# A change to a kernel

A Trainium2 kernel in raw Bass. Each change is traced through the code before it is run; then its result is given, and at the end why.

## The inputs

From the reference program:

~~~python
D_MODEL = 1024
BATCH = 1
SEQ = 1024
DEPTH = 2
DEC_BATCH = 8
DEC_SEQ = 16
PAST_LEN = 256
CHUNK = 64
META = 16
N_HEADS = 16
HEAD_DIM = 64
N_KV_A = 2
WINDOW = 128
WIN_CHUNKS = WINDOW // CHUNK
N_KV_B = 1
N_IDX_HEADS = 8
IDX_DIM = 64
TOPK_MAX = 256
Q_BLOCK = 128
D_FF = 2816
CONV_W = 3
NUM_BUCKETS = 32
MAX_DISTANCE = 128
EPS = 1e-6
N_A = (DEPTH + 1) // 2
N_B = DEPTH // 2
QKV_A = (N_HEADS + 2 * N_KV_A) * HEAD_DIM
QKV_B = (N_HEADS + 2 * N_KV_B) * HEAD_DIM
IN_B = QKV_B + N_IDX_HEADS * IDX_DIM + IDX_DIM + N_IDX_HEADS
SPLIT_B = (N_HEADS * HEAD_DIM, (N_HEADS + N_KV_B) * HEAD_DIM, QKV_B,
           QKV_B + N_IDX_HEADS * IDX_DIM, QKV_B + N_IDX_HEADS * IDX_DIM + IDX_DIM)
kernel_name = "hybrid_swa_sink_dsa_convffn_stream_step"
_drawn_inputs = setup_inputs
def setup_inputs(seed: int = 0) -> dict:
    key = jax.random.key(seed)
    ks = jax.random.split(key, 32)
    f32 = jnp.float32
    nbuf = min(WINDOW, PAST_LEN)
    def nrm(k, shape, scale=1.0):
        return jax.random.normal(k, shape, f32) * scale
    return {
        "x_prompt": nrm(ks[0], (BATCH, SEQ, D_MODEL)),
        "x_sample": nrm(ks[1], (DEC_BATCH, DEC_SEQ, D_MODEL)),
        "cache_meta_k_a": nrm(ks[2], (N_A, DEC_BATCH, META, N_KV_A, HEAD_DIM)),
        "cache_meta_v_a": nrm(ks[3], (N_A, DEC_BATCH, META, N_KV_A, HEAD_DIM)),
        "cache_win_k_a": nrm(ks[4], (N_A, DEC_BATCH, nbuf, N_KV_A, HEAD_DIM)),
        "cache_win_v_a": nrm(ks[5], (N_A, DEC_BATCH, nbuf, N_KV_A, HEAD_DIM)),
        "cache_meta_k_b": nrm(ks[6], (N_B, DEC_BATCH, META, N_KV_B, HEAD_DIM)),
        "cache_meta_v_b": nrm(ks[7], (N_B, DEC_BATCH, META, N_KV_B, HEAD_DIM)),
        "cache_k_b": nrm(ks[8], (N_B, DEC_BATCH, PAST_LEN, N_KV_B, HEAD_DIM)),
        "cache_v_b": nrm(ks[9], (N_B, DEC_BATCH, PAST_LEN, N_KV_B, HEAD_DIM)),
        "cache_kidx_b": nrm(ks[10], (N_B, DEC_BATCH, PAST_LEN, IDX_DIM)),
        "state_conv": nrm(ks[11], (DEPTH, DEC_BATCH, CONV_W - 1, D_FF)),
        "meta_tokens": nrm(ks[12], (META, D_MODEL)),
        "rpe_table": nrm(ks[13], (NUM_BUCKETS, N_HEADS), 0.5),
        "g_attn": 1.0 + nrm(ks[14], (DEPTH, D_MODEL), 0.01),
        "g_ffn": 1.0 + nrm(ks[15], (DEPTH, D_MODEL), 0.01),
        "g_final": 1.0 + nrm(ks[16], (D_MODEL,), 0.01),
        "w_qkv_a": nrm(ks[17], (N_A, D_MODEL, QKV_A), D_MODEL ** -0.5),
        "sinks_a": nrm(ks[18], (N_A, N_HEADS), 0.5),
        "w_o_a": nrm(ks[19], (N_A, N_HEADS * HEAD_DIM, D_MODEL), (N_HEADS * HEAD_DIM) ** -0.5),
        "w_in_b": nrm(ks[20], (N_B, D_MODEL, IN_B), D_MODEL ** -0.5),
        "w_o_b": nrm(ks[21], (N_B, N_HEADS * HEAD_DIM, D_MODEL), (N_HEADS * HEAD_DIM) ** -0.5),
        "w_gate": nrm(ks[22], (DEPTH, D_MODEL, D_FF), D_MODEL ** -0.5),
        "w_up": nrm(ks[23], (DEPTH, D_MODEL, D_FF), D_MODEL ** -0.5),
        "conv_w": nrm(ks[24], (DEPTH, CONV_W, D_FF), CONV_W ** -0.5),
        "conv_b": nrm(ks[25], (DEPTH, D_FF), 0.01),
        "w_down": nrm(ks[26], (DEPTH, D_FF, D_MODEL), D_FF ** -0.5),
    }
def setup_inputs(seed=0):
    import zlib
    import numpy as np
    out = dict(_drawn_inputs(seed))
    spreads = {}
    factors = {'g_attn': 2.943, 'g_ffn': 2.876, 'g_final': 5.714, 'sinks_a': 7.798, 'conv_b': 3.336}
    for name, (base, spread) in spreads.items():
        noise = np.random.default_rng([zlib.crc32(name.encode()), seed]).standard_normal(out[name].shape)
        drawn = base * np.exp(spread * noise) if base else spread * noise
        out[name] = __import__('jax').numpy.asarray(drawn.astype(out[name].dtype))
    for name, factor in factors.items():
        out[name] = (out[name] * factor).astype(out[name].dtype)
    return out
~~~

## The kernel

This version passes the check below. Parts that the changes do not touch are left out, as marked.

~~~python
from contextlib import ExitStack
import numpy as np
import concourse.bass as bass
from concourse import mybir
F32 = mybir.dt.float32
F32R = mybir.dt.float32r
I32 = mybir.dt.int32
I16 = mybir.dt.int16
U16 = mybir.dt.uint16
BF16 = mybir.dt.bfloat16
ALU = mybir.AluOpType
ACT = mybir.ActivationFunctionType
P = 128
# ... lines 14 to 23 left out
KV_A = 2
# ... lines 25 to 78 left out
def build(nc, a, out):
    with ExitStack() as ctx:
        def sem(name):
            return ctx.enter_context(nc.semaphore(name))
        def sb(name, shape, dt=F32, at=None):
            return (at or ctx).enter_context(nc.sbuf_tensor(name, shape, dt))
        def region(size, *layouts):
            got = {}
            for layout in layouts:
                with ExitStack() as st:
                    used = 0
                    for name, shape, dt in layout:
# ... lines 91 to 94 left out
                        t = st.enter_context(nc.sbuf_tensor(name, shape, dt))
# ... lines 96 to 103 left out
        ident = sb("ident", [P, P])
# ... lines 105 to 128 left out
        hreg = region(
# ... lines 130 to 134 left out
            [("skip_scm", [P, SCW], F32), ("skip_m01", [P, 416], F32), ("skip_sc_s", [P, 288], F32),
             ("low_keep", [P, 9, P], F32), ("kvtok", [P, 10, P], F32),
# ... lines 137 to 142 left out
        h = hreg["h"]
# ... lines 144 to 174 left out
             ("to_stream", [P, DEC_BATCH, P], F32), ("kit_s", [P, 2, PAST], F32), ("wi_rows", [P, DEC_BATCH], F32)],
        )
        q, OH = x3["q"], x3["oh"]
        x4 = region(
            4 * (3 * T + 1024) + 96,
            [("ga", [P, GA], F32), ("ac", [P, GA], F32), ("gb", [P, T], F32)],
            [("sq0", [P, T], F32), ("sq1", [P, T], F32), ("acc", [P, T], F32)],
            [("skip_t0", [P, T], F32), ("skip_t1", [P, T], F32), ("skip_t2", [P, T], F32), ("brow", [HEADS, FLEN], F32)],
            [("kt0", [P, T], F32), ("kt1", [P, T], F32), ("vf", [P, T], F32),
             ("kts_a", [P, 2, 320], F32), ("sbias_a", [P, 2, 160], F32)],
            [("skip_k", [P, 2 * T], F32), ("pta_v", [P, 2, 512], F32), ("skip_v1", [P, T - 1024], F32), ("pta_s", [P, 512], F32)],
            [("ptb_x", [P, 2, 512], F32), ("skip_p1", [P, T - 1024], F32), ("skip_kt", [P, T], F32), ("xb2", [P, XBW], F32)],
            [("kit", [P, T], F32), ("kt2", [P, T], F32), ("ki_old", [P, 4, 2, P], F32),
             ("ki_spare", [P, T - 1024], F32), ("rl1", [P, 1024], F32)],
            [("skip_k0", [P, T], F32), ("kit2", [P, T], F32)],
            [("kts_b", [P, 2, 288], F32), ("sbias_b", [P, 2, 288], F32),
             ("skip1", [P, 3 * T - 1152], F32), ("to_rows", [P, DEC_BATCH, P], F32)],
        )
        def psum(name, shape, at=None):
            return (at or ctx).enter_context(nc.psum_tensor(name, shape, F32))
        with ExitStack() as st:
            far = [psum(f"ps_far{i}", [P, 1024], st) for i in range(2)]
            near = psum("ps_near", [P, 512], st)
# ... lines 198 to 203 stand in the diff
        ident_in = sem("identity_in")
        gains_in = sem("gains_in")
        x_in = [sem(f"x_in{i}") for i in range(10)]
        dve_setup = sem("dve_setup")
        pe_tr = sem("pe_transposed")
        tr_out = [sem("tr_out_dve"), sem("tr_out_act")]
        w_raw = [sem("w_raw_in0"), sem("w_raw_in1")]
        w_hi_done = sem("w_hi_done")
        w_split = sem("w_split")
        mm_done = sem("gemm_done")
        evac = [sem("gemm_out0"), sem("gemm_out1")]
        xh_done = sem("x_hi_done")
        xl_done = sem("x_lo_done")
        sq_done = sem("square_done")
        acc_done = sem("squares_added")
        ss_done = sem("square_mean_done")
        ss_out = sem("square_mean_root_out")
        r_done = sem("rms_scale_done")
        rs_out = sem("final_roots_out")
        bias_out = sem("bias_rows_out")
        stores = sem("stores")
        chunks = []
        def w_cols(w, c0, n):
# ... lines 227 to 393 left out
        def pt_slot(layer, j):
# ... lines 395 to 398 left out
            return hreg["ptb_a"][:, k, :] if k < 2 else hreg["ptb_b"][:, k - 2, :] if k < 5 else x4["ptb_x"][:, k - 5, :]
# ... lines 400 to 448 left out
        srch = sem("search_step")
# ... lines 450 to 523 left out
        def take_probs(eng, copy, s, units, pt, who, unit0):
            n = s["n"]
            for i, (g, i0, blocks) in enumerate(s["t"]):
# ... lines 527 to 532 left out
                bank, dst = tb[g % 2], pt(n - 1)
# ... lines 534 to 550 left out
        def pre_take_a(eng, copy, g, b, n, is_dve=False):
# ... lines 552 to 556 left out
            copy(x4["kts_a"][:, b % 2, :], tb[g % 2][:, 0:320]).then_inc(tr_out[g % 2], 1)
# ... lines 558 to 566 left out
        def ffn_act(act, copy, l, j0):
            def tile(F, u, i, jd):
                wait_at(act, conv_step, 3 * F + 3, 6, i)
                ac = x4["ac"]
                act.activation(ac[:, 0:GA - 2], ac[:, 0:GA - 2], ACT.Gelu_apprx_tanh).then_inc(gel_done, 1)
                wait_at(act, prod_done, F + 1, 2, i)
# ... lines 573 to 581 left out
        def ffn_dve(dve, l, j0):
# ... lines 583 to 587 left out
            def at_f(F, i):
                f = F - F0 if i is None else 2 * i + (F - F0)
                return slice(f, f + 1) if i is None else bass.ds(f, 1)
            def gate_take(F, u, j, i):
                cc = convc[u]
                wait_at(dve, conv_step, 3 * F, 6, i)
                dve.tensor_copy(cc[:], convT[:, l, at_f(F, i), :].rearrange("p a n -> p (a n)")).then_inc(cc_done, 1)
                wait_at(dve, mm_done, j + 1, 12, i)
                src = ps[j % 2]
                dve.tensor_tensor(ga[:, 2:2 + 2 * CH].rearrange("p (c n) -> p c n", c=2), src[:, 0:2, 0:CH],
                                  R[:, 0:2 * CH].rearrange("p (c n) -> p c n", c=2), ALU.mult)
                dve.tensor_tensor(ga[:, 2 + 2 * CH:2 + MAIN], src[:, 2, 0:MAIN - 2 * CH], Rm, ALU.mult)
                dve.tensor_tensor(gs[:, :, 2:], src[:, 2, MAIN - 2 * CH:MAIN - 2 * CH + SAMPLE]
                                  .rearrange("p (b t) -> p b t", b=DEC_BATCH), Rs, ALU.mult).then_inc(evac[j % 2], 1)
            def tap_first(F, u, j, i):
                cc, fs = convc[u], at_f(F, i)
                wait_at(dve, cc_done, 2 * F + 1, 4, i)
                dve.tensor_copy(gs[:, :, 0:2], cc[:, 0:16].rearrange("p (b w) -> p b w", b=DEC_BATCH)).then_inc(cc_done, 1)
                wait_at(dve, evac[j % 2], j // 2 + 1, 6, i)
                wait_at(dve, cc_done, 2 * F + 2, 4, i)
                dve.tensor_copy(cs[:, fs, 0:2], ga[:, MAIN:MAIN + 2].unsqueeze(1))
                dve.tensor_copy(cs[:, fs, 2:18].rearrange("p a (b w) -> p (a b) w", w=2), gs[:, :, DEC_SEQ:])
                dve.tensor_scalar(x4["ac"][:, 0:GA - 2], ga[:, 0:GA - 2], cc[:, 16:17], cc[:, 19:20],
                                  ALU.mult, ALU.add).then_inc(conv_step, 1)
            def tap_next(F, u, w, i):
                cc, ac = convc[u], x4["ac"][:, 0:GA - 2]
                wait_at(dve, conv_step, 3 * F + w, 6, i)
                dve.scalar_tensor_tensor(ac, ga[:, w:w + GA - 2], cc[:, 16 + w:17 + w], ac, ALU.mult, ALU.add).then_inc(conv_step, 1)
            def gate(F, u, j, i):
                gate_take(F, u, j, i)
                tap_first(F, u, j, i)
                tap_next(F, u, 1, i)
                tap_next(F, u, 2, i)
            def up(F, u, j, i):
                wait_at(dve, gul_done, F, 2, i)
                wait_at(dve, mm_done, j + 1, 12, i)
                dve.tensor_tensor(c3(gb[:]), pse(j), c3(R[:]), ALU.mult).then_inc(evac[j % 2], 1)
                wait_at(dve, evac[j % 2], j // 2 + 1, 6, i)
                wait_at(dve, gel_done, F + 1, 2, i)
                ac = x4["ac"]
                dve.tensor_tensor(gb[:, 0:MAIN], gb[:, 0:MAIN], ac[:, 0:MAIN], ALU.mult)
                acs = ac[:, 2 + MAIN:GA].rearrange("p (b w) -> p b w", b=DEC_BATCH)[:, :, 0:DEC_SEQ]
                gv = gb[:, MAIN:MAIN + SAMPLE].rearrange("p (b t) -> p b t", b=DEC_BATCH)
                dve.tensor_tensor(gv, gv, acs, ALU.mult).then_inc(prod_done, 1)
                wait_at(dve, guh_done, F + 1, 2, i)
                dve.tensor_tensor(x3["gu_lo"][:, u, :], gb[:], x3["gu_hi"][:, u, :].bitcast(F32),
                                  ALU.subtract).then_inc(gul_done, 1)
# ... lines 635 to 655 left out
        def take_ctx(eng, copy, g0, who):
            for gi in range(6):
                g = g0 + gi
                if g % 2 != who:
                    continue
                n = min(4, FT - 4 * gi) * P
                eng.wait_ge(pe_tr, g + 1)
                copy(x3["ctx_rows"][:, 4 * gi * P:4 * gi * P + n], tb[g % 2][0:18, 0:n]).then_inc(tr_out[g % 2], 1)
# ... lines 664 to 692 left out
        def search_cols(c):
            if c < 6:
                o = sc_off[c + 2]
                return hreg["scm"][:, o + META:o + width_b(c + 2)]
            return hreg["sc_s"][:, 0:PAST + DEC_SEQ]
        def high_half(c):
            return search_cols(c).bitcast(I16)[:, 1::2]
        def low_half(c):
            return search_cols(c).bitcast(U16)[:, 0::2]
        def low_kept(c):
            n = search_cols(c).shape[1]
            if c < 4:
                o = sum(P * (i + 3) for i in range(c))
                return hreg["low_keep"][:].rearrange("p a n -> p (a n)").bitcast(U16)[:, o:o + n]
            if c < 6:
                o = 1024 * (5 - c)
                return x4["ki_old"][:].rearrange("p b a n -> p (b a n)").bitcast(U16)[:, o:o + n]
            return x4["ki_spare"][:].bitcast(U16)[:, 0:n]
        S1, S2 = 15, 16
        CAND = {"sign": 1, "high": 2, "above": 3 + S1, "low": 4 + S1}
        COUNTS = {"sign": 0, "high": 1, "above": 1 + S1, "low": 2 + S1}
# ... lines 714 to 717 left out
        candm = small[:, 28:35]
        def rl(n):
            return hreg["rl0"] if n % 2 == 0 else x4["rl1"]
        def mask_b(t):
            if t < 2:
                return hreg["m01"][:, 144 * t:144 * t + width_b(t)]
            return hreg["scm"][:, sc_off[t]:sc_off[t] + width_b(t)]
        def pre_take_b(eng, copy, g, b, n, is_dve=False):
# ... lines 726 to 730 left out
            copy(x4["kts_b"][:, b % 2, 0:272], tb[g % 2][:, 0:272]).then_inc(tr_out[g % 2], 1)
        block = ctx.enter_context(nc.Block())
        @block.sync
        def _(sp):
# ... lines 735 to 768 left out
            sp.dma_start(ident[:], a["c_ident"]).then_inc(ident_in, 16)
# ... lines 770 to 799 left out
            sp.dma_start(bias_dram.rearrange("h p f -> h p f"), x4["brow"][:].unsqueeze(1).to_broadcast([HEADS, P, FLEN])).then_inc(bias_out, 16)
# ... lines 801 to 823 left out
            def load_stream_a(b):
# ... lines 825 to 829 left out
                kk = x12["sa_k"][:, s, :].rearrange("p (g a d) -> p g a d", g=KV_A, a=2)
                two = lambda x: x.rearrange("t (g d) -> t g d", g=KV_A)
                own = x12["ktok"][new, 1, :]
                for dst, src in ((kc[0:16, :, 0], two(mk[b])), (kc[0:16, :, 1], two(mk[b])),
                                 (kc[16:32, :, 0], two(own)), (kc[16:32, :, 1], two(own)),
                                 (kk[:, :, 0], two(ck[b])), (kk[:, :, 1], two(ck[b]))):
# ... lines 836 to 900 left out
            kitok = hreg["kitok"]
# ... lines 902 to 925 left out
            sp.dma_start(x4["kt2"][64:128, :], x4["kt2"][0:64, :]).then_inc(kb_dup, 16)
            for g in range(G_KV_B + 1, G_KV_B + 3):
                sp.wait_ge(tr_out[g % 2], g // 2 + 1)
            kvtok = hreg["kvtok"]
            for kv, (ip, im, isam) in enumerate(((6, 9, 14), (7, 10, 15))):
                d = slice(HD * kv, HD * (kv + 1))
                sp.dma_start(out[ip][0, 0, :, 0].rearrange("(a p) d -> p a d", p=P), kvtok[:, 0:8, d]).then_inc(stores, 16)
                sp.dma_start(out[im][0, 0, :, 0], kvtok[0:META, 9, d]).then_inc(stores, 16)
                sp.dma_start(out[isam][0, :, :, 0].rearrange("b t d -> (b t) d"), kvtok[:, 8, d]).then_inc(stores, 16)
            def load_stream(b):
# ... lines 936 to 938 left out
                for dst, src in ((hreg["sb_kc"][0:META, s, 0:HD], a["cache_meta_k_b"][0, b, :, 0]),
                                 (hreg["sb_kc"][0:META, s, HD:], a["cache_meta_k_b"][0, b, :, 0]),
                                 (hreg["sb_k"][:, s, :, 0:HD], a["cache_k_b"][0, b, :, 0].rearrange("(a p) d -> p a d", p=P)),
                                 (hreg["sb_k"][:, s, :, HD:], a["cache_k_b"][0, b, :, 0].rearrange("(a p) d -> p a d", p=P))):
# ... lines 943 to 945 left out
                for dst, src in ((hreg["sb_vc"][0:META, s, :], a["cache_meta_v_b"][0, b, :, 0]),
                                 (hreg["sb_vc"][META:32, s, :], kvtok[16 * b:16 * b + 16, 8, HD:]),
                                 (hreg["sb_v"][:, s, :, :], a["cache_v_b"][0, b, :, 0].rearrange("(a p) d -> p a d", p=P))):
# ... lines 949 to 954 left out
            sp.wait_ge(srch, SRCH_OPS)
# ... lines 956 to 960 left out
            for r in range(2):
                sp.dma_start(rreg["vbd"][16 * r:16 * r + 16, 0, HD * r:HD * (r + 1)], kvtok[0:META, 9, HD:]).then_inc(vbd_in, 16)
# ... lines 963 to 983 left out
        def _(pool):
            def split(c, n=P, waits=None):
# ... lines 986 to 990 left out
                pool.tensor_tensor(wlo[c % 3][:, :, 0:n], raw[c % 2][:, :, 0:n],
                                   whi[c % 3][:, :, 0:n].bitcast(F32), ALU.subtract).then_inc(w_split, 1)
# ... lines 993 to 1000 left out
            def split_ffn(c0, m):
# ... lines 1002 to 1005 left out
                with pool.Fori(0, FT // 2 - 1) as i:
                    for k in range(6):
# ... lines 1008 to 1017 left out
                        pool.tensor_tensor(wlo[c % 3][:], raw[c % 2][:], whi[c % 3][:].bitcast(F32),
                                           ALU.subtract).then_inc(w_split, 1)
# ... lines 1020 to 1045 left out
            def split_output(layer, n):
# ... lines 1047 to 1052 left out
                pool.tensor_tensor(XL[:, pr, cols(t)], o, OH[:, pr, cols(t)].bitcast(F32), ALU.subtract).then_inc(p_out, 1)
# ... lines 1054 to 1060 left out
            def add_masks(n):
# ... lines 1062 to 1068 left out
                if t >= 2:
                    pool.wait_ge(srch, tile_masks(t))
# ... lines 1071 to 1077 left out
                pool.tensor_tensor(dst, bias, mask.unsqueeze(1).to_broadcast([P, 2, mask.shape[1]]), ALU.add).then_inc(p_comb, 1)
# ... lines 1079 to 1098 left out
            def scale_rows(i):
                j = J_PB + i
                pool.wait_ge(evac[j % 2], j // 2 + 1)
                dst = x4["kt2"][:] if i == 5 else q[:, i - 6, :]
                pool.tensor_tensor(dst, dst, R[:], ALU.mult).then_inc(p_scaled, 1)
# ... lines 1104 to 1129 left out
        def _(pe):
# ... lines 1131 to 1146 left out
            def square_sum(m, g):
# ... lines 1148 to 1150 left out
                for i in range(NCH):
                    if i == 2:
                        pe.wait_ge(ss_out, 3 * m + 1)
                    pe.matmul(tb[i % 2][:, 0:CH], mean_w[:], x4["acc"][:, i * CH:(i + 1) * CH],
# ... lines 1155 to 1198 left out
            def ctx_transposes(l, g0):
                pe.wait_ge(conv_step, 3 * FT * (l + 1))
                for gi in range(6):
                    tr_free(g0 + gi)
                    for f in range(4 * gi, min(4 * gi + 4, FT)):
                        mm = pe.transpose(tb[(g0 + gi) % 2][0:18, (f - 4 * gi) * P:(f - 4 * gi + 1) * P], cs[:, f, :], ident[:])
                    mm.then_inc(pe_tr, 1)
            def attention(units, steps, scores, values):
                n_units = len(units)
                for s in steps:
# ... lines 1209 to 1214 left out
                    if s["ot"] is not None:
# ... lines 1216 to 1218 left out
                        pe.transpose(tb[s["ot"] % 2][:, 0:P], scores["op"][:, pr % 2, :], ident[:]).then_inc(pe_tr, 1)
# ... lines 1220 to 1226 left out
                    for g, i0, blocks in s["t"]:
# ... lines 1228 to 1231 left out
                        for i, (c, rows) in enumerate(blocks):
                            mm = pe.transpose(tb[g % 2][0:rows, i * P:(i + 1) * P], x[:, c:c + rows], ident[:])
                        mm.then_inc(pe_tr, 1)
            def prompt(layer, scores, values, meta_values, n_vbd):
                def transposes(g):
# ... lines 1237 to 1242 left out
                    for i, b in enumerate(g["blocks"]):
                        if b == "rinv":
                            pe.wait_ge(p_rinv, NP * layer + n + 1)
                            for r in range(2):
                                mm = pe.matmul(tb[j % 2][HD * r:HD * (r + 1), P * i:P * (i + 1)],
                                               stat(2, n, r).to_broadcast([P, HD]), ident[:], start=True, stop=True)
                        else:
                            c = meta_col(layer, t) if b == "meta" else xcol(layer, t, *b)
                            mm = pe.transpose(tb[j % 2][:, P * i:P * (i + 1)], x[:, c:c + P], ident[:])
# ... lines 1252 to 1287 left out
            for k in range(KT):
                mm = pe.transpose(tb[0][:, k * 5:(k + 1) * 5], x3["grow"][:, k * P:(k + 1) * P], ident[0:5, 0:5])
            mm.then_inc(pe_tr, 1)
            for g in range(1, G_X):
                tt, kk = divmod(g - 1, 2)
                if kk == 0:
                    pe.wait_ge(x_in[tt], 16)
                tr_free(g)
                for i in range(4):
                    k = 4 * kk + i
                    if tt < 9:
                        mm = pe.transpose(tb[g % 2][:, i * P:(i + 1) * P], x12["x_in"][:, tt, k * P:(k + 1) * P], ident[:])
                    else:
                        mm = pe.transpose(tb[g % 2][:, i * META:(i + 1) * META], x12["m_in"][:, k * P:(k + 1) * P], ident[0:META, 0:META])
                mm.then_inc(pe_tr, 1)
            def constants():
                pe.wait_ge(const_in, 16 * N_CONST)
                for l in range(2):
                    g = G_X + l
                    tr_free(g)
                    for f in range(FT):
                        mm = pe.transpose(tb[g % 2][:, f * 20:(f + 1) * 20], x3["crow"][:, l, f * P:(f + 1) * P], ident[0:20, 0:20])
# ... lines 1310 to 1312 left out
                pe.matmul(tb[g % 2][0:HEADS, 0:FLEN], x3["tab"][:], x3["bsel"][:], start=True, stop=True).then_inc(pe_tr, 1)
# ... lines 1314 to 1324 left out
            for gi in range(2):
                g = G_KV_A + gi
                tr_free(g)
                for i in range(4):
                    mm = pe.transpose(tb[g % 2][:, i * P:(i + 1) * P], x4["vf"][:, cols(4 * gi + i)], ident[:])
# ... lines 1330 to 1332 left out
            pe.transpose(tb[g % 2][:, 0:P], x4["vf"][:, 0:P], ident[:])
            pe.transpose(tb[g % 2][:, P:2 * P], x4["vf"][:, MAIN:MAIN + SAMPLE], ident[:]).then_inc(pe_tr, 1)
            g = G_KV_A + 3
            tr_free(g)
            for i, c in enumerate((cols(QT - 1), slice(MAIN, MAIN + SAMPLE), slice(0, P))):
                for kv in range(KV_A):
                    mm = pe.transpose(tb[g % 2][:, i * P + kv * HD:i * P + (kv + 1) * HD], kt_a(kv)[64:128, c], ident[64:128, 64:128])
            mm.then_inc(pe_tr, 1)
            def pre_a(b, g):
                pe.wait_ge(sa_in[b % 2], 96 * (b // 2 + 1))
                for kv in range(KV_A):
                    for src, rows, c in ((x12["sa_kc"], 32, 0), (x12["sa_k"], P, 32)):
                        v = src[0:rows, b % 2, kv * P:(kv + 1) * P]
                        mm = pe.transpose(tb[g % 2][:, kv * 160 + c:kv * 160 + c + rows], v, ident[0:rows, 0:rows])
# ... lines 1347 to 1408 left out
            for par in range(2):
                g = G_KI + par
                tr_free(g)
                for i, tt in enumerate((range(0, 5), range(5, 9))[par]):
                    c = cols(tt) if tt < 8 else slice(MAIN, MAIN + SAMPLE)
                    mm = pe.transpose(tb[g % 2][:, 72 * i:72 * (i + 1)], x4["kit"][0:72, c], ident[0:72, 0:72])
                mm.then_inc(pe_tr, 1)
            gemm(C_PB + 2, J_PB + 2, XH, XL)
            def index_products(m0, m1):
# ... lines 1418 to 1421 left out
                for m in range(m0, m1):
# ... lines 1423 to 1426 left out
                    for p in range(2):
                        r = slice(HD * p, HD * (p + 1))
                        mm = pe.matmul(far[p][:, o:o + x["c1"] - x["c0"]], hreg[f"qi{x['i'] % 2}"][r, cols(x["t"])],
# ... lines 1430 to 1436 left out
            def cached(b):
# ... lines 1438 to 1440 left out
                for i in range(2):
                    mm = pe.transpose(tb[g % 2][:, P * i:P * (i + 1)], x4["ki_old"][:, b % 4, i, :], ident[:])
# ... lines 1443 to 1450 left out
                n = NIX + b
                if b + 1 < DEC_BATCH:
                    cached(b + 1)
                g = G_KIS + b
                pe.wait_ge(tr_out[g % 2], g // 2 + 1)
                pe.wait_ge(ix_relu, 2 * NIXC + b - 1)
                for p in range(2):
                    r = slice(64 * p, 64 * p + 64)
                    lhs = x3["qis"][r, b, :, :].rearrange("p h t -> p (h t)")
                    pe.matmul(far[n % 2][r, 0:PAST], lhs, x3["kit_s"][r, b % 2, :], start=True, stop=True)
                    mm = pe.matmul(far[n % 2][r, PAST:PAST + DEC_SEQ], lhs, (x4["kit2"] if p else x4["kit"])[r, scols(b)],
                                   start=True, stop=True)
                mm.then_inc(ix_raw, 1)
                if b:
                    add_stream(b - 1)
            add_stream(DEC_BATCH - 1)
            pe.wait_ge(sc_done, 1)
            gemm(C_PB + 5, J_PB + 5, XH, XL)
            gemm(C_PB + 6, J_PB + 6, XH, XL)
            gemm(C_PB + 7, J_PB + 7, XH, XL)
            pe.wait_ge(p_scaled, 1)
            for gi in range(3):
                if gi == 2:
                    gemm(C_PB + 8, J_PB + 8, XH, XL)
                g = G_KV_B + gi
                tr_free(g)
                for i in range(4 if gi < 2 else 2):
                    tt = 4 * gi + i
                    c = cols(tt) if tt < 8 else slice(MAIN, MAIN + SAMPLE) if tt == 8 else slice(0, P)
                    mm = pe.transpose(tb[g % 2][:, P * i:P * (i + 1)], x4["kt2"][:, c], ident[:])
                mm.then_inc(pe_tr, 1)
            for i in range(9, len(proj_b)):
                gemm(C_PB + i, J_PB + i, XH, XL)
            def pre_b(b, g):
                pe.wait_ge(kb_in[b % 3], 64 * (b // 3 + 1))
                pe.transpose(tb[g % 2][:, 0:META], hreg["sb_kc"][0:META, b % 3, :], ident[0:META, 0:META])
                for i in range(2):
                    mm = pe.transpose(tb[g % 2][:, META + P * i:META + P * (i + 1)], hreg["sb_k"][:, b % 3, i, :], ident[:])
                mm.then_inc(pe_tr, 1)
            def stream_b(n, u):
                b, p = u["b"], u["p"]
                if n >= 2:
                    pe.wait_ge(s_red, NU_A + n - 1)
                if b >= 0:
                    pe.wait_ge(tr_out[u["kts_g"] % 2], u["kts_g"] // 2 + 1)
                pe.wait_ge(s_qrows, 2 * (DEC_BATCH + 1 + b + 2))
                lhs = rreg["q_rows"][:, (b + 2) % 2, P * p:P * (p + 1)]
                x = far[n % 2]
                if b < 0:
                    pe.matmul(x[:, 0:META], lhs, x4["kt2"][:, 0:META], start=True, stop=True).then_inc(s_scores, 1)
                    return
                kts, sel, m = x4["kts_b"][:, b % 2, :], x4["to_rows"][:, b, :], hreg["sc_s"]
                pe.matmul(x[:, 0:META], lhs, kts[:, 0:META], start=True, stop=True)
                pe.matmul(x[:, 16:32], lhs, x4["kt2"][:, scols(b)], start=True, stop=False)
                pe.matmul(x[:, 16:32], sel, m[:, PAST:PAST + DEC_SEQ], start=False, stop=True)
                pe.matmul(x[:, 32:288], lhs, kts[:, META:META + PAST], start=True, stop=False)
                pe.matmul(x[:, 32:288], sel, m[:, 0:PAST], start=False, stop=True).then_inc(s_scores, 1)
            def pair_scores_b(n):
                t, pr = divmod(n, 8)
                F, o = far_keys(t), near_at(n)
                lhs = [q[HD * r:HD * (r + 1), pr, cols(t)] for r in range(2)]
                keys = [x4["kt2"][HD * r:HD * (r + 1), :] for r in range(2)]
# ... lines 1513 to 1518 left out
                if t < 3:
                    if n >= 2:
                        pe.wait_ge(p_min, 2 * (NP + n - 2) + 2)
                    if F:
                        far_part(0, F)
                else:
# ... lines 1525 to 1527 left out
                    mm = far_part(0, min(F, 512))
# ... lines 1529 to 1531 left out
                    if F > 512:
                        far_part(512, F)
                for r in range(2):
                    o_w = o + META * (r == 1 and t < 7)
                    mm = pe.matmul(far[r][:, o_w:o_w + nw], lhs[r], keys[r][:, META + F:META + F + nw], start=True, stop=True)
# ... lines 1537 to 1545 left out
            def values_b(n, u):
# ... lines 1547 to 1550 left out
                vs = ([hreg["kvtok"][0:META, 9, HD:]] if b < 0 else
                      [hreg["sb_vc"][0:32, b % 3, :]] + [hreg["sb_v"][:, b % 3, i, :] for i in range(2)])
# ... lines 1553 to 1568 left out
            prompt(1, pair_scores_b, lambda pr, tile: hreg["kvtok"][:, tile, HD:], lambda pr: rreg["vbd"][:, 0, :], 96)
# ... lines 1570 to 1583 left out
            for gi in range(18):
                g = G_FIN + gi
                tt, kk = divmod(gi, 2)
                c = cols(tt) if tt < 8 else slice(MAIN, MAIN + SAMPLE)
                tr_free(g)
                for i in range(4):
                    mm = pe.transpose(tb[g % 2][:, P * i:P * (i + 1)], h[:, 4 * kk + i, c], ident[:])
                mm.then_inc(pe_tr, 1)
        def take_rows(eng, copy, g):
            eng.wait_ge(pe_tr, g + 1)
            bank = tb[g % 2]
            if g == 0:
                src, dst = bank[:, 0:40].rearrange("p (k n) -> p k n", k=KT), gT[:]
            elif g < G_X:
                tt, kk = divmod(g - 1, 2)
                if tt < 9:
                    c = cols(tt) if tt < 8 else slice(MAIN, MAIN + SAMPLE)
                    src, dst = bank[:, :].rearrange("p (k n) -> p k n", k=4), h[:, 4 * kk:4 * kk + 4, c]
                else:
                    src = bank[:, 0:4 * META].rearrange("p (k n) -> p k n", k=4)
                    dst = h[:, 4 * kk:4 * kk + 4, 0:META]
# ... lines 1605 to 1609 left out
        def take_pair_probs(eng, copy, layer, g):
            j, bank, slot = g["j"], tb[g["j"] % 2], pt_slot(layer, g["j"])
# ... lines 1612 to 1619 left out
        def take_kv_a(eng, copy, g):
            eng.wait_ge(pe_tr, g + 1)
            i = g - G_KV_A
            bank = tb[g % 2]
# ... lines 1624 to 1633 left out
        def _(act):
            def copy(dst, src, scale=1.0):
                return act.activation(dst, src, ACT.Copy, scale=scale)
            def norm(m, j_prev):
# ... lines 1638 to 1649 left out
                for i in range(NCH if m < 4 else 0):
                    act.wait_ge(ss_done, 3 * m + i + 1)
                    act.activation(R[:, i * CH:(i + 1) * CH], tb[i % 2][:, 0:CH], ACT.Sqrt, bias=eps[:, 0:1]).then_inc(ss_out, 1)
            def attention(units, steps, x_of, w_of, op, out_lo, pt, pt_w, unit0, pair0, pre):
                nu = len(units)
                for s in steps:
# ... lines 1656 to 1658 left out
                    if s["ot"] is not None:
                        g, u = s["ot"], units[n - 3]
                        act.wait_ge(pe_tr, g + 1)
                        bank = tb[g % 2]
# ... lines 1663 to 1675 left out
                    if 2 <= n < nu + 2 and units[n - 2]["last"]:
# ... lines 1677 to 1681 left out
                        copy(op[:, pr % 2, :].rearrange("p (a d) -> p a d", a=2),
                             po[:, 0:HD].unsqueeze(1).to_broadcast([P, 2, HD]), rinv[:, i:i + 1]).then_inc(s_oout, 1)
# ... lines 1684 to 1744 left out
            def take_cached(b):
# ... lines 1746 to 1749 left out
                copy(x3["kit_s"][:, b % 2, :], tb[g % 2][:, 0:PAST]).then_inc(tr_out[g % 2], 1)
            take_cached(0)
            for b in range(DEC_BATCH):
                if b + 1 < DEC_BATCH:
                    take_cached(b + 1)
                relu_stream(b)
            def counts(view, cand_at, n_before):
                act.wait_ge(cand_new, cand_at)
                for k, c in enumerate(ACT_COLS):
                    x = view(c)
                    if k == 2:
                        act.wait_ge(act_cnt, 3 * n_before + 1)
                    out_ = x4["rl1"][:].bitcast(BF16)[:, 1024 * (k % 2):1024 * (k % 2) + x.shape[1]]
                    act.activation(out_, x, ACT.Sign, bias=candm[:, c:c + 1], scale=-1.0,
                                   accum_out=cnt[:, c:c + 1]).then_inc(act_cnt, 1)
            def take_projection(i):
                j = J_PB + i
                act.wait_ge(mm_done, j + 1)
                if i == 5:
                    copy(c3(x4["kt2"][:]), pse(j)).then_inc(evac[j % 2], 1)
                else:
                    copy(c3(q[:, i - 6, :]), pse(j), -HD ** -0.5).then_inc(evac[j % 2], 1)
            def take_kv_b(g):
                act.wait_ge(pe_tr, g + 1)
                k = 4 * (g - G_KV_B)
                m = min(4, 10 - k)
                copy(hreg["kvtok"][:, k:k + m, :], tb[g % 2][:, 0:P * m].rearrange("p (k n) -> p k n", k=m)).then_inc(tr_out[g % 2], 1)
            act.wait_ge(ix_sum, DEC_BATCH)
            steps = ([("sign", 0, high_half)] + [("high", j, high_half) for j in range(S1)]
                     + [("above", 0, high_half)] + [("low", j, low_kept) for j in range(S2)])
            after = {4: 5, 7: 6, 10: 7, 13: 8, 17: 9, 20: 10, 23: 11, 27: 12, 30: 13}
            kv_after = {11: G_KV_B, 12: G_KV_B + 1, 15: G_KV_B + 2}
            for n, (kind, j, view) in enumerate(steps):
                counts(view, CAND[kind] + j, COUNTS[kind] + j)
                if n in after:
                    take_projection(after[n])
                if n in kv_after:
                    take_kv_b(kv_after[n])
            attention(UB, PLAN_B, lambda n: x12["xs_b"][:, n % 3, :], lambda u: u["w"], rreg["opa"], XL,
                      lambda n: x12["pts_b"][:, n % 2, :], 0, NU_A, NP_A, pre_take_b)
            prompt(1)
            norm(3, J_FFB)
            ffn_act(act, copy, 1, J_FFB)
            take_ctx(act, copy, G_CTX_B, 1)
            norm(4, J_FIN)
            act.wait_ge(mm_done, J_FIN + 1)
            act.activation(rs_f[:], far[0][:, 0:9], ACT.Sqrt, bias=eps[:, 0:1]).then_inc(rs_out, 1)
        @block.vector
        def _(dve):
            def copy(dst, src):
                return dve.tensor_copy(dst, src)
            def low_part(m, k):
                dve.wait_ge(xh_done, 8 * m + k + 1)
                g = gT[:, k, NORM_G[m]:NORM_G[m] + 1]
                dve.scalar_tensor_tensor(XL[:, k, :], h[:, k, :], g, XH[:, k, :].bitcast(F32),
                                         ALU.mult, ALU.subtract).then_inc(xl_done, 1)
# ... lines 1806 to 1832 left out
            def attention(units, steps, reduce_unit, out_lo, pt, unit0, pair0, pre, between=None):
                nu = len(units)
                for s in steps:
# ... lines 1836 to 1849 left out
                    if s["ot"] is not None:
                        g, u = s["ot"], units[n - 3]
                        dve.wait_ge(s_ohi, pair0 + u["pairs_before"] + 1)
                        bank = tb[g % 2]
                        for p in range(2):
                            dst, src = stream_out(out_lo, u, p, bank)
                            hi, _ = stream_out(OH, u, p, bank)
                            if src is not None:
                                ins = dve.tensor_tensor(dst, src, hi.bitcast(F32), ALU.subtract)
# ... lines 1859 to 1862 left out
            def prompt(layer, reduce_far, reduce_near, between=None):
                def finish(n):
# ... lines 1865 to 1870 left out
                    dve.tensor_tensor(rreg["o_scaled"][:, n % 2, :], out_bank(layer, n)[:, 0:P],
                                      pt_slot(layer, g["j"])[:, P * i:P * (i + 1)], ALU.mult).then_inc(p_mul, 1)
# ... lines 1873 to 1911 left out
            dve.tensor_tensor(sinkn[:], row15, sinkn[:], ALU.subtract).then_inc(s_srow, 1)
            dve.tensor_tensor(srow[:, :, 2], srow[:, :, 1], srow[:, :, 0], ALU.subtract).then_inc(s_srow, 1)
            for i, (kind, c0, _) in enumerate(proj_a):
# ... lines 1915 to 1917 left out
                if kind == "k":
                    dve.tensor_tensor(c3(x4["kt0"][0:64, :]), src[0:64], c3(R[0:64, :]), ALU.mult)
                    ins = dve.tensor_tensor(c3(x4["kt1"][64:128, :]), src[64:128], c3(R[64:128, :]), ALU.mult)
                elif kind == "v":
                    ins = dve.tensor_tensor(c3(x4["vf"][:]), src, c3(R[:]), ALU.mult)
                else:
                    ins = dve.scalar_tensor_tensor(c3(q[:, c0 // P, :]), src, -HD ** -0.5, c3(R[:]), ALU.mult, ALU.mult)
# ... lines 1925 to 1973 left out
            dve.tensor_tensor(c3(x4["kit"][0:72, :]), pse(J_PB)[0:72], c3(R[0:72, :]), ALU.mult).then_inc(evac[J_PB % 2], 1)
            dve.wait_ge(parked, 16)
            dve.wait_ge(ctx_out, 32)
            def take_qi(i):
                j = J_PB + 1 + i
                dve.wait_ge(mm_done, j + 1)
                dst, src = hreg[f"qi{i % 2}"], ps[j % 2]
# ... lines 1981 to 1983 left out
                dve.tensor_tensor(x3["qis"][:, :, i, :], src[:, 2, o:o + SAMPLE].rearrange("p (b t) -> p b t", b=DEC_BATCH),
                                  R[:, MAIN:MAIN + SAMPLE].rearrange("p (b t) -> p b t", b=DEC_BATCH), ALU.mult)
                dve.tensor_tensor(c3(dst[:]), pse(j), c3(R[:]), ALU.mult).then_inc(evac[j % 2], 1)
            take_qi(0)
            kitok = hreg["kitok"]
            for par in range(2):
# ... lines 1990 to 1992 left out
                src = tb[g % 2][:, 0:72 * n].rearrange("p (k c) -> p k c", k=n)
                dve.tensor_copy(kitok[:, 5 * par:5 * par + n, 0:HD], src[:, :, 0:HD])
                dve.tensor_scalar(kitok[:, 5 * par:5 * par + n, HD:], src[:, :, HD:], wi_scale, None, ALU.mult).then_inc(tr_out[g % 2], 1)
            take_qi(1)
            def add_scores(n):
# ... lines 1998 to 2001 left out
                w = kitok[:, t, HD + hd:HD + hd + 1]
                src = rl(n)[:, 0:P * (t + 1)]
                if hd == 0:
                    dve.tensor_scalar(dst, src, w, None, ALU.mult).then_inc(ix_acc, 1)
                else:
                    dve.wait_ge(ix_acc, n if p else n - 2 * (QT - 2) + 2)
                    dve.scalar_tensor_tensor(dst, src, w, dst, ALU.mult, ALU.add).then_inc(ix_acc, 1)
            for g in (G_KI, G_KI + 1):
                dve.wait_ge(tr_out[g % 2], g // 2 + 1)
            for n in range(half):
                add_scores(n)
            take_qi(2)
            take_qi(3)
            for n in range(half, NIX):
                add_scores(n)
            dve.wait_ge(wi_in, 16 * IDX_HEADS)
            for b in range(DEC_BATCH):
                n = NIX + b
                dve.wait_ge(ix_relu, 2 * NIXC + b + 1)
                x = rl(n)[:, 0:272]
                dve.tensor_scalar(x, x, x3["wi_rows"][:, b:b + 1], None, ALU.mult).then_inc(ix_acc, 1)
            dve.wait_ge(ix_sum, DEC_BATCH)
# ... lines 2024 to 2030 stand in the diff
                ins.then_inc(srch, 1)
                step[0] += 1
                dve.wait_ge(srch, step[0])
            inadm = [search_cols(c)[0:64, P * (c + 2) + 64:P * (c + 3)] for c in range(6)]
            bufs = (x4["rl1"], x4["ki_old"][:].rearrange("p a b n -> p (a b n)"))
            unread = (hreg["m01"][:].bitcast(BF16), cs[:].rearrange("p f n -> p (f n)").bitcast(BF16))
            dve.wait_ge(sc_done, 1)
            dve.wait_ge(ix_acc, NIX + DEC_BATCH)
            dve.wait_ge(kth_in, 16)
            def counts(view, n_before, i=None, per=0):
                for k, c in enumerate(DVE_COLS):
                    x = view(c)
                    if n_before or k >= 2:
                        wait_at(dve, cnt_done, 4 * n_before + k - 1, 4 * per, i)
                    dve.tensor_scalar(unread[k % 2][:, 0:x.shape[1]], x, candm[:, c:c + 1], None, ALU.is_lt, ALU.add,
                                      accum_out=cnt[:, c:c + 1]).then_inc(cnt_done, 1)
                wait_at(dve, act_cnt, 3 * n_before + 3, 3 * per, i)
                wait_at(dve, cnt_done, 4 * n_before + 4, 4 * per, i)
            for c in range(6):
                ins = dve.memset(inadm[c], -BIG)
            done(ins)
            dve.memset(candm, -0.5).then_inc(cand_new, 1)
            dve.wait_ge(cand_new, 1)
            done(dve.tensor_tensor(tmp, M_, K_, ALU.mult))
            done(dve.tensor_tensor(kk, W_, tmp, ALU.subtract))
            done(dve.tensor_tensor(need, K_, N1, ALU.subtract))
            counts(high_half, COUNTS["sign"])
            done(dve.tensor_tensor(pred, cnt, kk, ALU.is_le))
            done(dve.tensor_scalar(sign, pred, 2.0, -1.0, ALU.mult, ALU.add))
            done(dve.tensor_tensor(need, need, pred, ALU.mult))
            done(dve.tensor_tensor(need, need, N1, ALU.add))
            done(dve.tensor_tensor(need, need, M_, ALU.mult))
            done(dve.tensor_tensor(kk, W_, need, ALU.subtract))
            def flip(fill):
                for c in range(7):
                    x = search_cols(c)
                    ins = dve.tensor_scalar(x, x, sign[:, c:c + 1], None, ALU.mult)
                done(ins)
                for c in range(6):
                    ins = dve.memset(inadm[c], fill)
                done(ins)
            def bits(view, kind, top, rounds, unroll):
                for k in range(unroll + 1):
                    ins = dve.memset(bv[:, k:k + 1], 2.0 ** (top - k))
                done(ins)
                dve.memset(candm, 2.0 ** top - 0.5).then_inc(cand_new, 1)
                base = step[0]
# ... lines 2078 to 2084 stand in the diff
                        dve.scalar_tensor_tensor(candm, pred, bv[:, j:j + 1], above, ALU.mult, ALU.add).then_inc(cand_new, 1)
                    wait_at(dve, cand_new, CAND[kind] + unroll, unroll, i)
                    dve.scalar_tensor_tensor(bv, bv, 2.0 ** -unroll, bv, ALU.mult, ALU.bypass).then_inc(srch, 1)
                    wait_at(dve, srch, base + 2 * unroll + 1, 2 * unroll + 1, i)
                step[0] += rounds * (2 * unroll + 1)
                dve.wait_ge(cand_new, CAND[kind] + rounds * unroll)
            flip(-1.0)
            bits(high_half, "high", 14, 3, 5)
            high = F(0 + 43)
            done(dve.tensor_copy(high, candm))
            for c in range(7):
                ins = dve.scalar_tensor_tensor(low_kept(c), high_half(c), high[:, c:c + 1], low_half(c), ALU.is_equal, ALU.mult)
            done(ins)
            dve.tensor_scalar(candm, candm, 0.5, None, ALU.add).then_inc(cand_new, 1)
            dve.wait_ge(cand_new, CAND["above"])
            counts(high_half, COUNTS["above"])
# ... lines 2101 to 2110 stand in the diff
            assert step[0] == SRCH_OPS, step[0]
            def mask_step(c, k, start):
                x = search_cols(c)
                n = x.shape[1]
                A, B = eq[:, 0:n], nth[:, 0:n]
                t1, n1 = thr[:, c:c + 1], need[:, c:c + 1]
                dve.wait_ge(srch, start + k)
                if k == 0:
                    dve.tensor_scalar(x, x, sign[:, c:c + 1], None, ALU.mult).then_inc(srch, 1)
                elif k == 1:
                    if c < 6:
                        dve.memset(inadm[c], -BIG).then_inc(srch, 1)
                    else:
                        dve.memset(hreg["m01"][:], 0.0).then_inc(srch, 1)
                elif k == 2:
                    dve.tensor_scalar(B, x, t1, None, ALU.is_gt, ALU.add, accum_out=cnt[:, c:c + 1]).then_inc(srch, 1)
                elif k == 3:
                    dve.tensor_scalar(A, x, t1, None, ALU.is_equal)
                    dve.tensor_tensor(n1, K_[:, c:c + 1], cnt[:, c:c + 1], ALU.subtract).then_inc(srch, 1)
                elif k == 4:
                    dve.tensor_tensor_scan(B, A, A, 0.0, ALU.add, ALU.bypass).then_inc(srch, 1)
                elif k == 5:
                    dve.scalar_tensor_tensor(A, B, n1, A, ALU.is_le, ALU.mult).then_inc(srch, 1)
                elif k == 6:
                    dve.scalar_tensor_tensor(A, x, t1, A, ALU.is_gt, ALU.add).then_inc(srch, 1)
                elif k == 7:
                    dve.tensor_scalar(x, A, -BIG, BIG, ALU.mult, ALU.add).then_inc(srch, 1)
# ... lines 2138 to 2140 left out
            dve.wait_ge(srch, step[0] + MASK_STEPS)
            dve.memset(hreg["m01"][0:64, 80:144], BIG).then_inc(masks, 1)
            dve.memset(hreg["m01"][0:64, 144 + 208:416], BIG).then_inc(masks, 1)
            for c in range(6):
                dve.memset(hreg["scm"][:, sc_off[c + 2]:sc_off[c + 2] + META], 0.0).then_inc(masks, 1)
# ... lines 2146 to 2153 left out
            for r in range(2):
                dve.tensor_copy(rreg["kbd"][HD * r:HD * (r + 1), META * r:META * (r + 1)],
                                x4["kt2"][HD * r:HD * (r + 1), 0:META]).then_inc(kbd_done, 1)
# ... lines 2157 to 2166 left out
            def reduce_far_b(n, r):
                t, F = n // 8, far_keys(n // 8)
# ... lines 2169 to 2172 left out
                if r == 0:
                    dve.wait_ge(srch, tile_masks(t))
                x0 = 0 if r == 0 else width_b(t) + CW
                f0 = 512 * (n % 2) if t < 3 else 0
                dve.tensor_tensor_reduce(x_of(1, n)[:, x0:x0 + F], far[r][:, f0:f0 + F], mask_b(t)[:, META:META + F],
# ... lines 2178 to 2213 left out
            for gi in range(18):
                g = G_FIN + gi
                tt, kk = divmod(gi, 2)
                dve.wait_ge(pe_tr, g + 1)
                dve.scalar_tensor_tensor(x12["yt"][:, tt, 512 * kk:512 * (kk + 1)], tb[g % 2][:], rs_f[:, tt:tt + 1],
                                         x12["gfin"][:, 512 * kk:512 * (kk + 1)], ALU.mult, ALU.mult).then_inc(tr_out[g % 2], 1)
# ... lines 2220 to 2243 left out
~~~

## The check

Each version is built for the chip and then run in the instruction-level simulator with its race detector on. The run must end, and the outputs must be finite and agree with the reference within bounds. A version can fail by a data race, a semaphore race, a deadlock, NaN or inf, wrong values, a read of memory that it has not written, or a refusal by the build. The simulator fills memory that was never written with NaN and refuses most reads of bytes that still belong to an earlier tile. The race detector takes semaphore waits and drains, with what follows from them, as order. Queue order serves between TensorE's matmuls and transposes, except in the row-tile case below; on another engine it does not order a compute instruction's write after an earlier compute instruction's read, whatever the distance. It also counts as data races, when nothing orders them, two engines on one PSUM bank and 32-partition quadrant, reads included; two matmuls from different row tiles of one tiling mode into one bank and quadrant; and two Pool instructions in which different Q7 cores both read or both write the same 16 partitions, the cores being counted from each operand's start partition. A wait on an engine's compute instruction covers its earlier compute instructions. Most reads of SBUF or PSUM bytes last written under another tensor's name are refused, padding included.

## Change 1, to the kernel above

~~~diff
--- before.py
+++ after.py
@@ -198,6 +198,9 @@
             po = psum("ps_out", [P, 512], st)
         with ExitStack() as st:
             ps = [psum(f"ps_gemm{i}", [P, NCH, 512], st) for i in range(2)]
+        with ExitStack() as st:
+            st.enter_context(nc.psum_tensor("ps_before_state", [P, 2 * 512 + 400], F32))
+            state = psum("ps_search_state", [P, 16], st)
         psum("ps_region", [P, 6 * 512])
         tb = [psum(f"ps_tr{i}", [P, 512]) for i in range(2)]
         const_in = sem("const_in")
@@ -2024,7 +2027,8 @@
             dve.tensor_copy(hreg["sc_s"][:, 0:272], near[:, 0:272]).then_inc(sc_done, 1)
             def F(o, n=7):
                 return small[:, o:o + n]
-            sign, kk, above, pred, tmp, need, bv = F(0), F(14), F(21), F(35), F(43), F(50), F(57, 6)
+            sign, pred, tmp, need, bv = F(0), F(35), F(43), F(50), F(57, 6)
+            kk, above, bits_made = state[:, 0:7], state[:, 8:15], F(21)
             K_, N1, W_, M_ = (kth_c[:, i, :] for i in range(4))
             step = [0]
             def done(ins):
@@ -2078,7 +2082,7 @@
                 with dve.Fori(0, rounds) as i:
                     for j in range(unroll):
                         wait_at(dve, cand_new, CAND[kind] + j, unroll, i)
-                        dve.tensor_tensor(above, candm, bv[:, j + 1:j + 2].to_broadcast([P, 7]), ALU.subtract).then_inc(srch, 1)
+                        dve.tensor_scalar(above, candm, bv[:, j + 1:j + 2], None, ALU.subtract).then_inc(srch, 1)
                         counts(view, COUNTS[kind] + j, i, unroll)
                         dve.tensor_tensor(pred, cnt, kk, ALU.is_le).then_inc(srch, 1)
                         wait_at(dve, srch, base + 2 * j + 2, 2 * unroll + 1, i)
@@ -2101,10 +2105,10 @@
             done(dve.tensor_tensor(kk, kk, W_, ALU.add))
             done(dve.tensor_tensor(kk, kk, cnt, ALU.subtract))
             bits(low_kept, "low", 15, 4, 4)
-            done(dve.tensor_copy(above.bitcast(I16)[:, 1::2], high))
-            done(dve.tensor_copy(above.bitcast(U16)[:, 0::2], candm))
+            done(dve.tensor_copy(bits_made.bitcast(I16)[:, 1::2], high))
+            done(dve.tensor_copy(bits_made.bitcast(U16)[:, 0::2], candm))
             thr = pred
-            done(dve.tensor_tensor(thr, above, sign, ALU.mult))
+            done(dve.tensor_tensor(thr, bits_made, sign, ALU.mult))
             n0 = 4 * (COUNTS["low"] + S2)
             eq = x12["eq"][:].bitcast(BF16)
             nth = x12["nth"][:].bitcast(U16)
~~~

### Trace

1. The diff, hunk by hunk.
   - PSUM hunk: inside an `ExitStack` it opens a placeholder `ps_before_state` of [P, 1424] fp32, then `state` of [P, 16]. Both close before `ps_region` (6 × 512 columns) takes the same space.
   - Search names: `kk` moves from `F(14)` to `state[:, 0:7]`, and `above` from `F(21)` to `state[:, 8:15]`. `bits_made` is the old SBUF `F(21)`.
   - Loop of `bits`: `tensor_tensor(above, candm, bv broadcast, subtract)` becomes `tensor_scalar(above, candm, bv[:, j+1:j+2], None, subtract)`, with the same `srch` increment.
   - Tail: the final 16-bit halves and the product with `sign` use `bits_made` instead of `above`.

2. Where does `state` lie? Before it, the stacks start at PSUM offset 0: `far` 0 and 1 are 2 banks each, `near` and `po` one each, giving banks 0 to 5. The second stack puts `ps_gemm0` ([P, NCH, 512], NCH = 3, as `ps_region` of 6 × 512 and `src[:, 2, ...]` agree) on banks 0 to 2 and `ps_gemm1` on banks 3 to 5. The placeholder is 1424 × 4 = 5696 bytes. `state` then starts at byte 5696. Bank 2 covers bytes 4096 to 6143, so `state` is columns 400 to 415 of bank 2. If the allocator rounded up to a bank, it would start at 6144, bank 3, which is `ps_gemm1`. Either place lies under a gemm buffer and inside `ps_far1` (banks 2 and 3).

3. Do bytes collide? The third chunk of a gemm is read as `src[:, 2, MAIN - 2 * CH:MAIN - 2 * CH + SAMPLE]`, which ends at 1168 − 2·CH. Three chunks of CH must hold T, at least 1168 columns, so CH is about 390. With `state` at column 400 the bytes miss the gemm's columns 0 to CH. The placement looks chosen for the gap behind the chunk. No overwrite follows in bank 2, but the bank is shared over all four quadrants.

4. Are the new operands legal on VectorE? `tensor_tensor(kk, W_, tmp)` has SBUF inputs and an fp32 PSUM output. `tensor_tensor(pred, cnt, kk, is_le)` and `tensor_tensor(kk, kk, cnt)` have one PSUM input each. `scalar_tensor_tensor(candm, pred, bv[:, j:j+1], above, ...)` also has one. The Trainium skill's page on PSUM allows at most one tensor input from PSUM and 4-byte writes, so these pass. The 2-byte writes at the end go to `bits_made` in SBUF, not to PSUM. That is right: these narrow writes, `[:, 1::2]` and `[:, 0::2]`, would be damaged in PSUM.

5. Is the new `tensor_scalar` the same arithmetic? Each row computes candm − bv[j+1]. That is the value the broadcast gave. `bv` has unroll+1 columns, so j+1 is at most 5 or 4, within the memset columns and within `F(57, 6)`. The increment stays one on `srch`, so `base + 2 * unroll + 1` per trip and `SRCH_OPS` are unchanged.

6. First write and order on VectorE. `kk` is written by `done(...)` before `pred` is formed; `done` waits on `srch`. In the loop `above` is written, `counts` runs, `pred` is written, and the wait at `base + 2*j + 2` covers both `srch` increments before `above` is read. For j = 0 of the first trip that is base + 2: one from `above`, one from `pred`. The next write of `above` waits on `cand_new`, incremented by the instruction that read it. No hazard inside this queue. `bits_made` has both halves written and each step passed through `done` before `thr` is formed.

7. Does another engine touch bank 2 while the search runs? TensorE code: `pe.wait_ge(sc_done, 1)`, then `gemm(C_PB + 5, J_PB + 5, XH, XL)`, `gemm(C_PB + 6, J_PB + 6, ...)`, `gemm(C_PB + 7, J_PB + 7, ...)`. Buffer choice is `ps[j % 2]`, so of the jobs J_PB+5 and J_PB+6 exactly one writes `ps[0]` (banks 0 to 2) and the other `ps[1]` (banks 3 to 5). Whatever the parity of J_PB, bank 2 and bank 3 are both written.

8. Could a wait hold those gemms off? The gemm body is left out. To reuse a buffer it needs job j − 2 taken: for jobs 5 and 6 these are jobs J_PB+3 and J_PB+4, taken by `take_qi(2)` and `take_qi(3)`, which stand on VectorE well before the search. Printed code shows no TensorE wait on `srch` before them. VectorE, after its waits on `sc_done`, `ix_acc` and `kth_in`, runs `done(dve.tensor_tensor(kk, W_, tmp, ALU.subtract))`. There is no `mm_done` wait there. So the write of `kk` and the matmuls of the `ps[0]` job both follow `sc_done`, with nothing between them.

9. Could it be closed later? ScalarE takes job 5 after step 4 of its counts and job 6 after step 7. `after` then runs to job 13 at step 30. A take such as `copy(c3(x4["kt2"][:]), pse(j))` reads all three banks, bank 2 included for even j, while VectorE goes on to read `kk` for `pred` and write `above`. ScalarE signals `act_cnt`, and `evac`, which VectorE does not await in the search. As each evac frees a buffer, TensorE writes the next job, again unordered against `kk` and `above`. Were the start in bank 3 instead, the odd jobs would do the same, and on the same bytes.

10. Is disjointness of columns enough? The PSUM page says two engines on one bank and quadrant collide at disjoint columns too, and the order must be kept by bank and quadrant. The check counts the pair as a race. `state` spans all 128 partitions, as the gemm output does, so no quadrant separates them. Before the change, the search's small vectors were in `small`, in SBUF, where the projections could overlap it freely.

11. Weighing. Arithmetic, operand rules, semaphore totals and the halves of the threshold hold. The fault is the overlap of the search's PSUM state with the projection gemms: the first meeting is the `kk` write against the matmuls of job J_PB+5 or J_PB+6, with ScalarE's takes following. No wait orders them on any schedule, so the forecast is a PSUM bank conflict reported as a data race.

Verdict before the run: it fails with a data race (chance of passing: 3 in 100).

### Result

The version failed with a data race.

~~~text
PsumBankConflict: PSUM bank conflict (core 0): DVE WRITE(ps_search_state) and the earlier PE WRITE(ps_gemm1) both use PSUM bank 3, partitions 0-31, and nothing orders them: the earlier instruction is PE instruction #7868 and engine DVE is only synchronized with PE instructions through #7861.
Prior Instruction I-7336 :  PE Matmult out=[dt.float32@ps_gemm1_set:[[1536, 128], [1, 390]]] in=[dt.float32r@xh_set:[[9360, 128], [1, 390]], dt.float32r@w_lo2_set:[[1024, 128], [1, 128]]] start_tensor_calc=False stop_tensor_calc=False tile_size=(128, 128) tile_position=(0, 0) 
Current Instruction I-16652 : DVE TensorTensor wait:S[search_step]>=2 out=[dt.float32@ps_search_state_set:[[16, 128], [1, 7]]] in=[dt.float32@kth_set+14:[[28, 128], [1, 7]], dt.float32@small_set+43:[[64, 128], [1, 7]]] op=AluOpType.subtract  update:S[search_step]++1
~~~

## Trying a fix

Steps 7 and 9 found this: `ps_search_state` landed in bank 3, where PE #7868 writes `ps_gemm1`; DVE is synchronized only through #7861. Gemms need banks 0 to 5. Bank 6 suffices if the value transposes and their takes follow the search, and DVE awaits the last take before masks.

~~~diff
--- before.py
+++ after.py
@@ -200,5 +200,5 @@
             ps = [psum(f"ps_gemm{i}", [P, NCH, 512], st) for i in range(2)]
         with ExitStack() as st:
-            st.enter_context(nc.psum_tensor("ps_before_state", [P, 2 * 512 + 400], F32))
+            st.enter_context(nc.psum_tensor("ps_before_state", [P, 6 * 512], F32))
             state = psum("ps_search_state", [P, 16], st)
         psum("ps_region", [P, 6 * 512])
@@ -1472,4 +1472,5 @@
             gemm(C_PB + 6, J_PB + 6, XH, XL)
             gemm(C_PB + 7, J_PB + 7, XH, XL)
+            pe.wait_ge(srch, SRCH_OPS)
             pe.wait_ge(p_scaled, 1)
             for gi in range(3):
@@ -1781,12 +1782,15 @@
             steps = ([("sign", 0, high_half)] + [("high", j, high_half) for j in range(S1)]
                      + [("above", 0, high_half)] + [("low", j, low_kept) for j in range(S2)])
-            after = {4: 5, 7: 6, 10: 7, 13: 8, 17: 9, 20: 10, 23: 11, 27: 12, 30: 13}
-            kv_after = {11: G_KV_B, 12: G_KV_B + 1, 15: G_KV_B + 2}
+            after = {4: 5, 7: 6, 10: 7}
             for n, (kind, j, view) in enumerate(steps):
                 counts(view, CAND[kind] + j, COUNTS[kind] + j)
                 if n in after:
                     take_projection(after[n])
-                if n in kv_after:
-                    take_kv_b(kv_after[n])
+            take_kv_b(G_KV_B)
+            take_kv_b(G_KV_B + 1)
+            take_projection(8)
+            take_kv_b(G_KV_B + 2)
+            for i in range(9, 14):
+                take_projection(i)
             attention(UB, PLAN_B, lambda n: x12["xs_b"][:, n % 3, :], lambda u: u["w"], rreg["opa"], XL,
                       lambda n: x12["pts_b"][:, n % 2, :], 0, NU_A, NP_A, pre_take_b)
@@ -2114,4 +2118,5 @@
             nth = x12["nth"][:].bitcast(U16)
             assert step[0] == SRCH_OPS, step[0]
+            dve.wait_ge(evac[(J_PB + 13) % 2], (J_PB + 13) // 2 + 1)
             def mask_step(c, k, start):
                 x = search_cols(c)
~~~

Bank 6 is `tb[0]`. Its earlier cached-key uses precede `ix_sum`, and its next use now follows `SRCH_OPS`, so jobs 5 to 7 still overlap the search without sharing a bank. Moving the takes removes the order that `act_cnt` gave VectorE before it writes `eq` and `nth`; the new `evac` wait restores it. The main risk is a left-out queue dependency that turns the later transposes into a deadlock, or another order that rested on the old take positions. Chance of passing: 82 in 100.

The patched version passed the check.

The run confirms bank 6 with later transposes; the patched version was not run on a chip. The patch cures the fault but adds more order than needed: jobs 8 to 13, in banks 0 to 5, now also wait for `SRCH_OPS` and lose their overlap with the search. That the `evac` wait is needed, and that earlier `tb[0]` uses precede `ix_sum`, rests on left-out lines; no hunk was tested alone.

## Why change 1 failed

The rule comes from the check and from the PSUM page of the Trainium skill: two engines on one bank and quadrant need an order, whatever the columns. Before the change `kk` and `above` lay in `small`, in SBUF, so the projections shared no PSUM bank with them.

A chip would be harmed: the page gives `PSUM_COLLISION`, status 1004 and mostly dropped writes when accesses coincide. Matmuls could also overwrite `kk` in bank 3 (not run).

The trace in hindsight. The forecast was right. Steps 7 and 8 decided it: the gemms after `sc_done` cover banks 0 to 5, and no printed `mm_done` wait for the job J_PB+5 or J_PB+6 precedes the `kk` write; those in `take_qi` reach J_PB+4 only. Step 2's placement at columns 400 to 415 of bank 2 was false; the message settles it as bank 3, the 6144-byte reading that the step kept as an alternative, so the gap of step 3 was never used. Step 11's first meeting is confirmed as the `kk` write against a matmul into `ps_gemm1`; which of the two jobs is not printed. Step 8 rested on the left-out gemm body. With `state` in bank 3, the takes by ScalarE out of `ps_gemm1` in step 9 were a further conflict (not run), while those out of `ps[0]`, in banks 0 to 2, were not; the patched version has none, since `state` lies in bank 6.

To carry over. When small vectors move from SBUF into PSUM, find the real bank after padding, then list every engine that uses any column of that bank in the same 32-partition quadrants during their whole lifetime and the wait that orders each one. A gap in the columns gives no protection.
